# A change to a kernel

A Trainium2 kernel in raw Bass. Each change is traced through the code before it is run; then its result is given, and at the end why.

## The inputs

From the reference program:

~~~python
D_MODEL = 1024
BATCH = 1
SEQ = 128
DEPTH = 2
DEC_BATCH = 1
DEC_SEQ = 512
PAST_LEN = 128
GRID_W = 64
WIN_H = 8
WIN_W = 16
H_A = 8
HD_A = 64
A_WIDTH = H_A * HD_A
H_B = 4
HD_B = 128
B_WIDTH = H_B * HD_B
D_FF = 2816
N_MOD = 9
CHUNK = 128
Q_BLOCK = 128
ROPE_THETA = 10000.0
EPS = 1e-6
IN_COLS = 3 * A_WIDTH + 4 * B_WIDTH + 4 * H_B + 2 * D_MODEL
kernel_name = "hybrid_natten_mlstm_diffusion_step"
_drawn_inputs = setup_inputs
def setup_inputs(seed: int = 0) -> dict:
    key = jax.random.key(seed)
    ks = jax.random.split(key, 32)
    nrm = lambda k, shape, s=1.0: jax.random.normal(k, shape, jnp.float32) * s
    b_gates = jnp.concatenate([
        nrm(ks[24], (DEPTH, H_B), 0.1),
        3.0 + nrm(ks[25], (DEPTH, H_B), 0.5),
        nrm(ks[26], (DEPTH, H_B), 0.1),
        3.0 + nrm(ks[27], (DEPTH, H_B), 0.5)], axis=-1)
    return {
        "x_prompt": nrm(ks[0], (BATCH, SEQ, D_MODEL)),
        "x_sample": nrm(ks[1], (DEC_BATCH, DEC_SEQ, D_MODEL)),
        "cache_k": nrm(ks[2], (DEC_BATCH, DEPTH, PAST_LEN, H_A, HD_A)),
        "cache_v": nrm(ks[3], (DEC_BATCH, DEPTH, PAST_LEN, H_A, HD_A)),
        "state_C": nrm(ks[4], (DEC_BATCH, DEPTH, 2, H_B, HD_B, HD_B), 0.1),
        "state_n": nrm(ks[5], (DEC_BATCH, DEPTH, 2, H_B, HD_B), 0.3),
        "state_m": nrm(ks[6], (DEC_BATCH, DEPTH, 2, H_B), 0.5),
        "c": nrm(ks[7], (DEC_BATCH, D_MODEL)),
        "c_ctx": nrm(ks[8], (D_MODEL,)),
        "w_ada": nrm(ks[9], (DEPTH, D_MODEL, N_MOD * D_MODEL), D_MODEL ** -0.5),
        "b_ada": nrm(ks[10], (DEPTH, N_MOD * D_MODEL), 0.02),
        "g_norm": 1.0 + nrm(ks[11], (DEPTH, 3, D_MODEL), 0.05),
        "w_up1": nrm(ks[12], (DEPTH, D_MODEL, 2 * D_FF), D_MODEL ** -0.5),
        "w_dn1": nrm(ks[13], (DEPTH, D_FF, D_MODEL), D_FF ** -0.5),
        "w_in": nrm(ks[14], (DEPTH, D_MODEL, IN_COLS), D_MODEL ** -0.5),
        "b_gates": b_gates,
        "g_qn": 1.0 + nrm(ks[15], (DEPTH, HD_A), 0.05),
        "g_kn": 1.0 + nrm(ks[16], (DEPTH, HD_A), 0.05),
        "rpb": nrm(ks[17], (DEPTH, H_A, 2 * WIN_H - 1, 2 * WIN_W - 1), 0.1),
        "g_hn": 1.0 + nrm(ks[18], (DEPTH, B_WIDTH), 0.05),
        "w_pa": nrm(ks[19], (DEPTH, A_WIDTH, D_MODEL), A_WIDTH ** -0.5),
        "w_pb": nrm(ks[20], (DEPTH, B_WIDTH, D_MODEL), B_WIDTH ** -0.5),
        "w_o": nrm(ks[21], (DEPTH, D_MODEL, D_MODEL), D_MODEL ** -0.5),
        "w_up2": nrm(ks[22], (DEPTH, D_MODEL, 2 * D_FF), D_MODEL ** -0.5),
        "w_dn2": nrm(ks[23], (DEPTH, D_FF, D_MODEL), D_FF ** -0.5),
    }
def setup_inputs(seed=0):
    import zlib
    import numpy as np
    out = dict(_drawn_inputs(seed))
    spreads = {}
    factors = {'state_C': 4.77, 'state_n': 4.484, 'state_m': 8.0, 'g_qn': 8.0, 'rpb': 8.0, 'g_hn': 4.675}
    for name, (base, spread) in spreads.items():
        noise = np.random.default_rng([zlib.crc32(name.encode()), seed]).standard_normal(out[name].shape)
        drawn = base * np.exp(spread * noise) if base else spread * noise
        out[name] = __import__('jax').numpy.asarray(drawn.astype(out[name].dtype))
    for name, factor in factors.items():
        out[name] = (out[name] * factor).astype(out[name].dtype)
    return out
~~~

## The kernel

This version passes the check below. Parts that the changes do not touch are left out, as marked.

~~~python
from contextlib import ExitStack
import concourse.bass as bass
from concourse import mybir
F32 = mybir.dt.float32
F32R = mybir.dt.float32r
ACT = mybir.ActivationFunctionType
ALU = mybir.AluOpType
AX_X = mybir.AxisListType.X
P = 128
D_MODEL = 1024
KT = D_MODEL // P
DEPTH = 2
GRID_W = 64
NLAT = 512
NCTX = 128
NTOK = NLAT + NCTX
ROWS = NLAT // GRID_W
H_A, HD_A = 8, 64
H_B, HD_B = 4, 128
# ... lines 20 to 22 left out
T1 = 384
T2 = NTOK - T1
R1 = T1 // GRID_W
CH = NTOK // P
LCH = NLAT // P
FF_PARTS = (8, 8, 6)
assert sum(FF_PARTS) * P == D_FF
VW = HD_B + 1
ROWP = 36
# ... lines 32 to 36 left out
C_ID, C_SEL, C_ON, C_ROT, C_MASK, C_RESET = 0, 128, 256, 384, 512, 768
# ... lines 38 to 42 left out
ROW_STEPS, ROW_ABS, ROW_M = 18, 1, 8
NUM_FWD, NUM_BWD = 9, 10
NUM_STEPS = H_B * (NUM_FWD + NUM_BWD)
JOBS = N_MOD // 3
JOB_W = 3 * D_MODEL
# ... lines 48 to 55 stand in the diff
X_UPD = 2 * 3 * KT + KT
X_IN = 16
H_TILES = 4 * KT
def build(nc, io):
# ... lines 60 to 75 stand in the diff
        cond = sb("cond", [P, KT, 2])
        job_par = sb("job_par", [P, JOBS * DEPTH * (JOB_T + KT)])
        mod = sb("mod", [P, N_MOD * KT, 2])
# ... lines 79 to 83 left out
        def area(at, *shape):
            n = 1
            for s in shape:
                n *= s
            a = pool[:, at:at + n]
            if len(shape) == 2:
                return a.rearrange("p (a b) -> p a b", b=shape[1])
            if len(shape) == 3:
                return a.rearrange("p (a b c) -> p a b c", b=shape[1], c=shape[2])
            return a
# ... lines 94 to 97 left out
        qkv = area(0, 12, NTOK)
# ... lines 99 to 105 left out
        wt, st, hnum = area(5120, NTOK), area(5760, NTOK), area(6400, CH, VW)
        c_out = area(7045, 2, VW)
        v_aug = area(7680, CH, H_B, VW)
# ... lines 109 to 111 left out
        num, kw = area(15380, CH, VW), area(16025, CH, P)
        col = area(16665, 4, CH * ROWP)
        row_gate, row_m_rel = area(17408, NTOK), area(18048, NTOK)
        row_exp, row_lf, row_b, row_m = (area(12820 + i * NTOK, NTOK) for i in range(4))
        row_g, row_a, row_w = area(15380, NTOK), area(16020, NTOK), area(18688, NTOK)
# ... lines 117 to 123 stand in the diff
        head_sel = const[:, C_SEL:C_SEL + P].rearrange("p (t r) -> p t r", r=16)
        mean_ones = const[:, C_ON:C_ON + P]
        rot = const[:, C_ROT:C_ROT + P]
        mask = const[:, C_MASK:C_MASK + 2 * P].rearrange("p (a b) -> p a b", b=P)
        reset = const[:, C_RESET:C_RESET + NTOK]
        mprev, dec = small[:, 0:8], small[:, 8:48].rearrange("p (a b) -> p a b", b=CH)
        hss, den = small[:, 48:68], small[:, 68:73]
        gcols = col.rearrange("p k (c r) -> p k c r", r=ROWP)
        bank = [ctx.enter_context(nc.psum_tensor(f"pair{b}", [P, 3, 512], F32)) for b in range(2)]
# ... lines 133 to 138 stand in the diff
            return bank[b][:, 2, :].rearrange("p (a b) -> p a b", b=T2)
        def by_column(ap):
            return ap.rearrange("p (c r) -> p r c", r=ROWS)
# ... lines 142 to 149 left out
        lo_ready = [sem("lo_ready0"), sem("lo_ready1")]
        strip_done = [sem("strip_done0"), sem("strip_done1")]
        taken = [sem("taken0"), sem("taken1")]
# ... lines 153 to 160 left out
        h_scaled, h_hi_ready, h_lo_ready = (sem(s) for s in ("h_scaled", "h_hi_ready", "h_lo_ready"))
# ... lines 162 to 175 left out
        row_step, row_act = sem("row_step"), sem("row_act")
        cols_done, cols_ready = sem("cols_done"), sem("cols_ready")
        c_in = [sem("c_in0"), sem("c_in1")]
        kq_done, mb_done, mb_taken, wt_ready, st_ready, kw_ready, upd_done = (sem(s) for s in (
            "kq_done", "mb_done", "mb_taken", "wt_ready", "st_ready", "kw_ready", "upd_done"))
        intra_done, inter_done, c_step, num_step = sem("intra_done"), sem("inter_done"), sem("c_step"), sem("num_step")
# ... lines 182 to 195 stand in the diff
        def filled(l, pair):
            return l * PAIRS + pair + 2
        def ada_steps(l, j):
# ... lines 199 to 213 left out
        def settle(eng):
            eng.sem_inc(settled, 1)
        block = ctx.enter_context(nc.Block())
        @block.sync
        def _(sp):
            for s in range(2):
                sp.sem_inc(raw_free[s], 1)
            def load(s, l, use, src):
                sp.wait_ge(raw_free[s], l * SPLITS[s] + use + 1)
                sp.dma_start(w_raw[:, s, 0:src.shape[-1]], src).then_inc(landed[s], 16)
# ... lines 224 to 256 left out
            with sp.Fori(0, DEPTH) as l:
# ... lines 258 to 263 left out
                sp.wait_ge(mods, l * (3 * JOBS) + 9)
                for h in range(H_A):
                    if h >= 2:
                        sp.wait_ge(s_taken, l * NUNIT + (h - 1) * CH)
                    sp.dma_start(bias[:, 3 * (h % 2):3 * (h % 2) + 3, :],
                                 io["bias"][bass.ds(l, 1), h].rearrange("a p k n -> p (a k) n")
                                 ).then_inc(bias_in[h % 2], 16)
                with sp.Fori(1, INB_PAIRS) as i:
# ... lines 272 to 285 stand in the diff
                ffn(l, (F2 + 1, F2), io["up2"], io["dn2a"], io["dn2b"], (2,))
            sp.wait_ge(x_upd, X_IN + DEPTH * X_UPD)
            sp.dma_start(io["y"], x[:]).then_inc(out_done, 16)
            sp.wait_ge(out_done, 16)
            sp.wait_ge(kv_out, DEPTH * 32)
            sp.wait_ge(cout_out, DEPTH * 8 * 16)
            sp.wait_ge(m_out, DEPTH * 32)
        @block.gpsimd
        def _(po):
            def split_lo(s, l, n):
                po.wait_ge(hi_ready[s], l * SPLITS[s] + n + 1)
                nc.gpsimd.tensor_tensor(w_lo[:, s, :], w_raw[:, s, :], w_hi[:, s, :].bitcast(F32),
                                        ALU.subtract).then_inc(lo_ready[s], 1)
                po.wait_ge(lo_ready[s], l * SPLITS[s] + n + 1)
                po.sem_inc(raw_free[s], 1)
            with po.Fori(0, DEPTH) as l:
# ... lines 302 to 311 left out
                po.dma_start(io["new_v"][bass.ds(l, 1)].rearrange("a p f t -> p (a f) t"),
                             qkv[:, 8:12, NLAT:NTOK]).then_inc(kv_out, 16)
                for s in range(2):
                    split_lo(s, l, INB + 1 - s)
                po.wait_ge(at_done, (l + 1) * CH)
                settle(po)
                po.dma_start(pool[:, 10260:10260 + NTOK + NLAT], io["rope"]).then_inc(rope_in, 16)
                with po.Fori(1, INB_PAIRS) as i:
# ... lines 320 to 350 stand in the diff
        @block.scalar
        def _(ac):
            ac.dma_start(const[:], io["const"]).then_inc(const_in, 16)
            ac.dma_start(cond[:], io["cond"]).then_inc(const_in, 16)
            ac.dma_start(job_par[:], io["job_par"]).then_inc(const_in, 16)
            ac.dma_start(x[:], io["x"]).then_inc(x_upd, X_IN)
            for s in range(2):
                ac.sem_inc(strip_done[s], 1)
# ... lines 359 to 361 left out
            def split_hi(s, l, n):
                ac.wait_ge(strip_done[s], l * SPLITS[s] + n + 1)
                ac.wait_ge(landed[s], (l * SPLITS[s] + n) * 16 + 16)
                nc.scalar.activation(w_hi[:, s, :], w_raw[:, s, :], ACT.Copy).then_inc(hi_ready[s], 1)
# ... lines 366 to 429 left out
            with ac.Fori(0, DEPTH) as l:
# ... lines 431 to 489 left out
                nc.scalar.activation(col[:, 1, :], m1[:, 180:360], ACT.Exp).then_inc(cols_ready, 1)
                nc.scalar.activation(small[:, 8:48], m1[:, 360:400], ACT.Exp).then_inc(cols_ready, 1)
                nc.scalar.activation(col[:, 2, :], m2[:, 0:180], ACT.Exp).then_inc(cols_ready, 1)
                nc.scalar.activation(col[:, 3, :], m2[:, 180:360], ACT.Exp, scale=-1.0).then_inc(cols_ready, 1)
                ac.wait_ge(cols_ready, l * 5 + 5)
                for n in range(2 * H_B):
                    h, back = n // 2, n % 2
                    ac.wait_ge(mb_taken, (l * 8 + n + 1) * 2)
# ... lines 498 to 507 stand in the diff
                    ac.wait_ge(strip_done[1], filled(l, OB + p))
                    nc.scalar.activation(ob_sig[:, 2 * p:2 * p + 2, 0:T1], piece1(p), ACT.Sigmoid).then_inc(ob_done, 1)
                    nc.scalar.activation(ob_sig[:, 2 * p:2 * p + 2, T1:NTOK], piece2(p), ACT.Sigmoid)\
                        .then_inc(taken[p], 1)
                    ac.wait_ge(taken[p], fills(l, OB + p) + 1)
                    for t in range(2 * p, 2 * p + 2):
                        nc.scalar.activation(ob_sig[:, t, :], ob_sig[:, t, :], ACT.Copy,
# ... lines 515 to 534 stand in the diff
        @block.tensor
        def _(pe):
            def passes(s, k, t, out1, out2, xh, xl, begin, end, shared=False):
                w = slice(k * P, (k + 1) * P)
                for j, (a, b) in enumerate(((w_hi, xh), (w_hi, xl), (w_lo, xh))):
                    first, last = begin and j == 0, end and j == 2
                    nc.tensor.matmul(out1, a[:, s, w], b[:, t, 0:T1], start=first, stop=last)
                    mm = nc.tensor.matmul(out2, a[:, s, w], b[:, t, T1:NTOK], start=first and not (shared and s == 1),
                                          stop=last and not (shared and s == 0))
                return mm
            def strip(s, l, n, out1, out2, xh, xl, tiles):
                pe.wait_ge(lo_ready[s], l * SPLITS[s] + n + 1)
                for k, t in enumerate(tiles):
                    mm = passes(s, k, t, out1, out2, xh, xl, k == 0, k == len(tiles) - 1)
                mm.then_inc(strip_done[s], 1)
            def pair(l, at, pos, xh, xl, tiles, ready=None, extra=0, q=0, tiles1=None):
                b = at % 2
                pe.wait_ge(taken[b], q + fills(l, at))
                out = [(bank[b][:, s, 0:T1], bank[b][:, 2, s * T2:(s + 1) * T2]) for s in range(2)]
                before = [q * 2 + (at + (extra if s == 0 else 0)) for s in range(2)]
                if ready is None:
                    for s in range(2):
                        strip(s, l, before[s], *out[s], xh, xl, tiles1 if s and tiles1 else tiles)
                    return
                for s in range(2):
                    pe.wait_ge(lo_ready[s], l * SPLITS[s] + before[s] + 1)
                for k in tiles:
                    pe.wait_ge(h_lo_ready, ready + (k + 1))
                    for s in range(2):
                        mm = passes(s, k, k, *out[s], xh, xl, k == 0, k == len(tiles) - 1, True)
                        if k == len(tiles) - 1:
                            mm.then_inc(strip_done[s], 1)
# ... lines 567 to 612 left out
            with pe.Fori(0, DEPTH) as l:
# ... lines 614 to 679 left out
                def weighted(u):
# ... lines 681 to 688 left out
                    for j in js:
                        mm = nc.tensor.matmul(pb[:, 1 + u % 2, 0:HD_A], p_t[:, u % 2, j * P:(j + 1) * P], values[j],
# ... lines 691 to 700 left out
                for c in range(CH):
                    if c >= 2:
                        pe.wait_ge(at_lo, l * CH + c - 1)
                    for f in range(4):
                        mm = nc.tensor.transpose(pa[:, c % 2, f * P:(f + 1) * P], att[:, c, f * P:(f + 1) * P], ident)
# ... lines 706 to 713 stand in the diff
                    nc.tensor.matmul(pa[:, t % 2, :], rot, qkv[:, t, 0:NLAT], start=True, stop=True)\
                        .then_inc(rot_done, 1)
                pe.wait_ge(rope_step, l * 24 + 24)
                for c in range(CH):
                    if c >= 2:
                        pe.wait_ge(kt_taken, l * CH + c - 1)
                    for h in range(H_B):
                        mm = nc.tensor.transpose((pa[:, 2, :], pb[:, 0, :])[c % 2][:, h * P:(h + 1) * P],
                                                 qkv[:, 4 + h, c * P:(c + 1) * P], ident)
                    mm.then_inc(kt_done, 1)
                for c in range(CH):
                    if c >= 2:
                        pe.wait_ge(va_taken, l * CH + c - 1)
                    for h in range(H_B):
                        mm = nc.tensor.transpose((pb[:, 1, :], pb[:, 2, :])[c % 2][:, h * P:(h + 1) * P],
# ... lines 729 to 732 left out
                rows = slice(0, ROWP)
                for out, pairs_ in ((m1, (row_g, row_a)), (m2, (row_w, row_m))):
                    for j, r in enumerate(pairs_):
                        for c in range(CH):
                            at = (j * CH + c) * ROWP
                            mm = nc.tensor.transpose(out[:, at:at + ROWP], r[rows, c * P:(c + 1) * P],
                                                     ident[rows, 0:ROWP])
                    if out is m1:
                        for n in range(2 * H_B):
                            e = P - 1 if n % 2 == 0 else 0
                            pick = ident[rows, row_of(n):row_of(n) + 1].broadcast_to([ROWP, P])
                            ends = row_a[rows, :].rearrange("p (c t) -> p c t", t=P)[:, :, e]
                            mm = nc.tensor.matmul(m1[:, 360 + n * CH:360 + (n + 1) * CH], pick, ends, start=True, stop=True)
                    mm.then_inc(cols_done, 1)
                pe.wait_ge(kt_taken, l * CH + CH)
# ... lines 748 to 753 stand in the diff
                    rest = 1 if n % 2 == 0 else 0
                    if n >= 1:
                        pe.wait_ge(num_step, steps_before(l, n - 1) + 5)
                        pe.wait_ge(cout_ready, g)
                    if n % 2 == 0:
                        for c in range(CH):
                            cc = slice(c * P, (c + 1) * P)
                            out = pa[:, 0, cc] if c < LCH else pa[:, 1, 0:P]
                            mm = nc.tensor.matmul(out, qkv[:, 4 + h, cc], qkv[:, h, cc], start=True, stop=True)
# ... lines 763 to 791 stand in the diff
                    pair(l, OB + p, p, h_hi, h_lo, range(KT), None, 1)
                pe.wait_ge(hb_step, l * 3 + 3)
                for c in range(CH):
                    if c >= 2:
                        pe.wait_ge(ht_prod, l * CH + c - 1)
# ... lines 797 to 806 stand in the diff
        @block.vector
        def _(dv):
            dv.sem_inc(g_lo_ready, 2)
            dv.sem_inc(ty_step, 1)
# ... lines 811 to 940 left out
            with dv.Fori(0, DEPTH) as l:
# ... lines 942 to 1006 left out
                with dv.Fori(0, INB_PAIRS // 2) as q:
                    for b in range(2):
                        dv.wait_ge(strip_done[1], q * 2 + filled(l, INB + b))
                        nc.vector.tensor_copy(qkv[:, bass.ds(q * 4 + 2 * b, 2), 0:T1], piece1(b))
                        nc.vector.tensor_copy(qkv[:, bass.ds(q * 4 + 2 * b, 2), T1:NTOK], piece2(b)).then_inc(taken[b], 1)
                dv.wait_ge(rope_in, l * 16 + 16)
                for t in range(8):
                    r, sc = l * 24 + 3 * t, 1.0 if t < 4 else HD_B ** -0.5
                    dv.wait_ge(rot_done, l * 8 + t + 1)
                    if t >= 2:
                        dv.wait_ge(rope_step, r - 3)
# ... lines 1018 to 1025 stand in the diff
                    nc.vector.tensor_tensor(qkv[:, t, 0:NLAT], qkv[:, t, 0:NLAT], rtmp[:, t % 2, :], ALU.add)\
                        .then_inc(rope_step, 1)
                dv.wait_ge(rope_step, l * 24 + 24)
                at = [l * ROW_STEPS]
                def step(ins):
                    ins.then_inc(row_step, 1)
                    at[0] = at[0] + 1
                    dv.wait_ge(row_step, at[0])
# ... lines 1034 to 1064 left out
                step(v.tensor_tensor(chunks(row_w[r0, :]), chunks(row_g[r0, :]),
                                     chunks(row_m_rel[r0, :])[:, :, P - 1:P].broadcast_to([ROWP, CH, P]), ALU.subtract))
                step(v.tensor_tensor(chunks(row_w[rb, :]), chunks(row_g[rb, :]),
# ... lines 1068 to 1084 stand in the diff
                                    gcols[:, 2, :, r:r + 1].broadcast_to([P, CH, P]), ALU.mult).then_inc(kw_ready, 1)
                    dv.wait_ge(upd_done, g + 1)
                    dv.wait_ge(c_in[n % 2], (l * 4 + n // 2) * 16 + 16)
                    for j in range(3):
                        if j >= 1:
                            dv.wait_ge(c_step, g * 3 + j)
                        v.scalar_tensor_tensor(c_seq[n % 2][:, j + 1, :], c_seq[n % 2][:, j, :], dec[:, n, order[j]:order[j] + 1],
                                               m1[:, j * VW:(j + 1) * VW], ALU.mult, ALU.add).then_inc(c_step, 1)
# ... lines 1093 to 1096 left out
                    v.tensor_tensor(st[:, 0:NLAT], wt[:, 0:NLAT], pa[:, 0, :], ALU.mult).then_inc(st_ready, 1)
                    v.tensor_tensor(st[:, NLAT:NTOK], wt[:, NLAT:NTOK], pa[:, 1, 0:P], ALU.mult).then_inc(st_ready, 1)
                    s0 = steps_before(l, n)
                    dv.wait_ge(intra_done, g + 1)
                    dv.wait_ge(inter_done, g + 1)
# ... lines 1102 to 1121 stand in the diff
                    dv.wait_ge(num_step, s0 + 6)
                    v.tensor_tensor(den, den, num[:, :, HD_B], ALU.max).then_inc(num_step, 1)
                    dv.wait_ge(num_step, s0 + 7)
                    v.reciprocal(den, den).then_inc(num_step, 1)
                    dv.wait_ge(num_step, s0 + 8)
                    out = hb[:, :, h * P:(h + 1) * P] if back == 0 else hnum[:, :, 0:HD_B]
                    if n == 0:
                        dv.wait_ge(m_out, l * 32 + 32)
                    v.tensor_tensor(out, num[:, :, 0:HD_B], den[:, :, None].broadcast_to([P, CH, HD_B]), ALU.mult)\
                        .then_inc(num_step, 1)
                    if back:
# ... lines 1133 to 1138 stand in the diff
                v.tensor_reduce(hss, pool[:, 10260:12820].rearrange("p (a b) -> p a b", b=P), AX_X, ALU.add)\
                    .then_inc(hb_step, 1)
                dv.wait_ge(hb_act, l * 2 + 2)
                hb20 = pool[:, 12820:15380].rearrange("p (a b) -> p a b", b=P)
                v.tensor_tensor(hb20, hb20, hss[:, :, None].broadcast_to([P, CH * H_B, P]), ALU.mult).then_inc(hb_step, 1)
# ... lines 1144 to 1151 stand in the diff
                    if c >= 2:
                        dv.wait_ge(ht_lo, l * CH + c - 1)
                    v.tensor_tensor(hbt[:, c % 2, :].rearrange("p (f t) -> p f t", f=4),
                                    (m1, m2)[c % 2][:, 0:512].rearrange("p (f t) -> p f t", f=4),
                                    ob_sig[:, :, c * P:(c + 1) * P], ALU.mult).then_inc(ht_prod, 1)
# ... lines 1157 to 1175 stand in the diff
def kernel(x_prompt, x_sample, cache_k, cache_v, state_C, state_n, state_m, c, c_ctx,
           w_ada, b_ada, g_norm, w_up1, w_dn1, w_in, b_gates, g_qn, g_kn, rpb, g_hn,
           w_pa, w_pb, w_o, w_up2, w_dn2):
# ... lines 1179 to 1183 left out
    def strips(w):
        w = A(w)
        l, k, n = w.shape
        return w.reshape(l, k // P, P, n // P, P).transpose(0, 3, 2, 1, 4).reshape(l, n // P, P, k)
# ... lines 1188 to 1190 left out
    def interleave(a, b):
        return np.stack([a, b], axis=2).reshape(a.shape[0], -1, *a.shape[2:])
# ... lines 1193 to 1195 left out
    def down(w):
        w, out, r = A(w), [], 0
        for n in FF_PARTS:
            out.append(strips(w[:, r:r + n * P]))
            r += n * P
        return np.concatenate(out[:2], axis=1), out[2]
# ... lines 1202 to 1208 stand in the diff
        wg[:, :, to:to + H_B] = win[:, :, aw + bw + j * H_B:aw + bw + (j + 1) * H_B]
    par = np.zeros((DEPTH, P, N_PAR), f32)
    par[:, :, P_GQK] = np.tile(A(g_qn), (1, 2))
# ... lines 1212 to 1226 left out
    pick = (np.arange(16)[:, None] == np.arange(1024)[None] // HD_A).astype(f32)
    const[:, C_ON:C_ON + P] = 1.0 / D_MODEL
    half = HD_B // 2
# ... lines 1230 to 1262 left out
    arrays = {
        "x": xs.T.reshape(KT, P, NTOK).transpose(1, 0, 2),
        "cond": np.stack([A(c)[0].reshape(KT, P).T, A(c_ctx).reshape(KT, P).T], axis=2),
        "const": const, "pick": pick, "rope": rope, "par": par, "bias": bias,
        "cache_k": A(cache_k)[0].reshape(DEPTH, P, 4, P).transpose(0, 3, 2, 1),
# ... lines 1268 to 1274 stand in the diff
            "new_c": (DEPTH, P, 2 * H_B, VW), "new_m": (DEPTH, 2, H_B, 1)}
    nc = bacc.Bacc("TRN2", target_bir_lowering=False, num_devices=1)
    io, feed = {}, {}
    for name, a in arrays.items():
        a = np.ascontiguousarray(a)
        feed[f"in_{name}"] = a
        io[name] = nc.dram_tensor(f"in_{name}", a.shape, F32, kind="ExternalInput").ap()
    for name, shape in outs.items():
        io[name] = nc.dram_tensor(f"out_{name}", shape, F32, kind="ExternalOutput").ap()
# ... lines 1284 to 1293 left out
~~~

## The check

Each version is built for the chip and then run in the instruction-level simulator with its race detector on. The run must end, and the outputs must be finite and agree with the reference within bounds. A version can fail by a data race, a semaphore race, a deadlock, NaN or inf, wrong values, a read of memory that it has not written, or a refusal by the build. The simulator fills memory that was never written with NaN and refuses most reads of bytes that still belong to an earlier tile.

## Change 1, to the kernel above

~~~diff
--- before.py
+++ after.py
@@ -48,8 +48,8 @@
 JOB_PARTS = JOB_W // 1024
 JOB_T = JOB_W // P
 FFN_PAIRS = D_FF // P + 3 * KT // 2
-INA_PAIRS, INB_PAIRS, OB_PAIRS, Y_PAIRS, O_PAIRS = 6, 6, 2, 2 * KT, KT // 2
-MIX_PAIRS = INA_PAIRS + INB_PAIRS + OB_PAIRS + Y_PAIRS + O_PAIRS
+INA_PAIRS, INB_PAIRS, YA_PAIRS, OB_PAIRS, YB_PAIRS, O_PAIRS = 6, 6, KT, 2, KT, KT // 2
+MIX_PAIRS = INA_PAIRS + INB_PAIRS + YA_PAIRS + OB_PAIRS + YB_PAIRS + O_PAIRS
 PAIRS = 2 * FFN_PAIRS + MIX_PAIRS
 SPLITS = (PAIRS + 1, PAIRS)
 BUF = PAIRS // 2
@@ -60,16 +60,22 @@
     with ExitStack() as ctx:
         def sb(name, shape, dt=F32):
             return ctx.enter_context(nc.sbuf_tensor(name, shape, dt))
+        def shared(name, shape):
+            with nc.sbuf_tensor(name + "32", shape, F32) as scratch:
+                pass
+            return sb(name, shape, F32R), scratch
         def sem(name):
             return ctx.enter_context(nc.semaphore(name))
         x = sb("x", [P, KT, NTOK])
         h_hi = sb("h_hi", [P, KT, NTOK], F32R)
         h_lo = sb("h_lo", [P, KT, NTOK], F32R)
-        g_hi = sb("g_hi", [P, 8, NTOK], F32R)
-        g_lo = sb("g_lo", [P, 8, NTOK], F32R)
+        g_hi, g_hi32 = shared("g_hi", [P, 8, NTOK])
+        g_lo, g_lo32 = shared("g_lo", [P, 8, NTOK])
         w_raw = sb("w_raw", [P, 2, 1024])
         w_hi = sb("w_hi", [P, 2, 1024], F32R)
         w_lo = sb("w_lo", [P, 2, 1024], F32R)
+        with nc.sbuf_tensor("b_hi", [P, H_B, NTOK], F32R) as b_hi, nc.sbuf_tensor("b_lo", [P, H_B, NTOK], F32R) as b_lo:
+            pass
         pool = sb("pool", [P, 19328])
         const = sb("const", [P, N_CONST])
         par = sb("par", [P, N_PAR])
@@ -117,7 +123,7 @@
         rtmp = area(12820, 2, NLAT)
         c_seq = [area(17408, LCH, VW), area(18688, LCH, VW)]
         hsq = area(10260, CH, 512)
-        ob_sig, y = area(0, H_B, NTOK), area(2560, KT, NTOK)
+        ob_sig = area(5120, H_B, NTOK)
         br_sig, ty = area(7680, 2, NTOK), area(8960, 2, NTOK)
         hbt = area(10260, 2, 512)
         ident, one = const[:, C_ID:C_ID + P], const[:, C_ONE:C_ONE + 1]
@@ -133,6 +139,8 @@
         m1 = ctx.enter_context(nc.psum_tensor("m1", [P, 512], F32))
         m2 = ctx.enter_context(nc.psum_tensor("m2", [P, 512], F32))
         pa, pb = bank
+        def y(d):
+            return (g_hi32 if d < 4 else g_lo32)[:, 4 + d % 4, :]
         def piece1(b):
             return bank[b][:, 0:2, 0:T1]
         def piece2(b):
@@ -182,14 +190,15 @@
         cout_ready, cout_out, m_out = sem("cout_ready"), sem("cout_out"), sem("m_out")
         hb_step, hb_act = sem("hb_step"), sem("hb_act")
         ht_done, ht_prod, ht_hi, ht_lo = (sem(s) for s in ("ht_done", "ht_prod", "ht_hi", "ht_lo"))
-        ob_done, br_done, ty_step = sem("ob_done"), sem("br_done"), sem("ty_step")
+        ob_done, ga_done, br_done, ty_step = sem("ob_done"), sem("ga_done"), sem("br_done"), sem("ty_step")
         out_done = sem("out_done")
         F1 = 0
         INA = FFN_PAIRS
         INB = INA + INA_PAIRS
-        OB = INB + INB_PAIRS
-        YS = OB + OB_PAIRS
-        OS = YS + Y_PAIRS
+        YA = INB + INB_PAIRS
+        OB = YA + YA_PAIRS
+        YB = OB + OB_PAIRS
+        OS = YB + YB_PAIRS
         F2 = OS + O_PAIRS
         def fills(l, pair):
             return l * BUF + pair // 2 + 1
@@ -272,14 +281,13 @@
                     for s in range(2):
                         load(s, l, INB + 1 - s + i,
                              io["w_in"][l, bass.ds(i * 2 + 12 + s, 1), :, :].rearrange("a p n -> p (a n)"))
+                def gated(first, gate_strips, out_strips):
+                    with sp.Fori(0, KT) as d:
+                        load(0, l, d + (first + 1), io["w_in"][l, bass.ds(d + gate_strips, 1), :, :].rearrange("a p n -> p (a n)"))
+                        load(1, l, d + first, io["w_pab"][l, bass.ds(d + out_strips, 1), :, :].rearrange("a p n -> p (a n)"))
+                gated(YA, 28, 0)
                 stream(l, OB_PAIRS, (OB + 1, OB), io["w_in"][:, 24:28])
-                with sp.Fori(0, KT) as d:
-                    for s in range(2):
-                        load(s, l, d * 2 + (YS + 1 - s),
-                             io["w_in"][l, bass.ds(d * 2 + 28 + s, 1), :, :].rearrange("a p n -> p (a n)"))
-                    for s in range(2):
-                        load(s, l, d * 2 + (YS + 2 - s),
-                             io["w_pab"][l, bass.ds(d * 2 + s, 1), :, :].rearrange("a p n -> p (a n)"))
+                gated(YB, 28 + KT, KT)
                 stream(l, O_PAIRS, (OS + 1, OS), io["w_o"])
                 sp.wait_ge(ht_lo, (l + 1) * CH)
                 settle(sp)
@@ -320,31 +328,35 @@
                     for s in range(2):
                         split_lo(s, l, i + INB + 1 - s)
                 for s in range(2):
-                    split_lo(s, l, OB + 1 - s)
+                    split_lo(s, l, YA + 1 - s)
                 po.wait_ge(row_step, l * ROW_STEPS + ROW_M)
                 settle(po)
                 po.dma_start(io["new_m"][bass.ds(l, 1), 0].rearrange("a h o -> (a h) o"),
                              row_m[0:H_B, NTOK - 1:NTOK]).then_inc(m_out, 16)
                 po.dma_start(io["new_m"][bass.ds(l, 1), 1].rearrange("a h o -> (a h) o"),
                              row_m[32:32 + H_B, NLAT:NLAT + 1]).then_inc(m_out, 16)
-                for n in range(2 * H_B):
-                    if n < 2:
-                        po.wait_ge(cols_done, (l + 1) * 2)
-                        po.wait_ge(row_step, (l + 1) * ROW_STEPS)
-                    else:
-                        po.wait_ge(inter_done, l * 8 + n - 1)
+                po.wait_ge(cols_done, (l + 1) * 2)
+                po.wait_ge(row_step, (l + 1) * ROW_STEPS)
+                def load_state(n):
                     settle(po)
                     po.dma_start(c_seq[n % 2][:, 0:1, :], io["state_c"][bass.ds(l, 1), :, n, :]
                                  .rearrange("a p n -> p a n")).then_inc(c_in[n % 2], 16)
+                def store_state(n):
+                    po.wait_ge(cout_ready, l * 8 + n + 1)
+                    settle(po)
+                    po.dma_start(io["new_c"][bass.ds(l, 1), :, n, :].rearrange("a p n -> p a n"),
+                                 c_out[:, n % 2:n % 2 + 1, :]).then_inc(cout_out, 16)
+                load_state(0)
+                load_state(1)
+                for n in range(2 * H_B):
+                    if 1 <= n < 2 * H_B - 1:
+                        po.wait_ge(inter_done, l * 8 + n)
+                        load_state(n + 1)
                     if n >= 1:
-                        po.wait_ge(cout_ready, l * 8 + n)
-                        settle(po)
-                        po.dma_start(io["new_c"][bass.ds(l, 1), :, n - 1, :].rearrange("a p n -> p a n"),
-                                     c_out[:, (n - 1) % 2:(n - 1) % 2 + 1, :]).then_inc(cout_out, 16)
-                po.wait_ge(cout_ready, l * 8 + 8)
-                settle(po)
-                po.dma_start(io["new_c"][bass.ds(l, 1), :, 7, :].rearrange("a p n -> p a n"),
-                             c_out[:, 1:2, :]).then_inc(cout_out, 16)
+                        store_state(n - 1)
+                    for s in range(2):
+                        split_lo(s, l, YA + n + 2 - s)
+                store_state(2 * H_B - 1)
                 with po.Fori(1, PAIRS - OB) as i:
                     for s in range(2):
                         split_lo(s, l, i + OB + 1 - s)
@@ -498,10 +510,16 @@
                     for c in range(CH):
                         nc.scalar.activation(wt[:, c * P:(c + 1) * P], wt[:, c * P:(c + 1) * P], ACT.Exp, scale=-1.0,
                                              bias=gcols[:, 0, c, 32 * back + h:32 * back + h + 1]).then_inc(wt_ready, 1)
+                    ac.wait_ge(strip_done[0], l * SPLITS[0] + (YA + n + 3))
+                    nc.scalar.activation(y(n)[:, 0:T1], pb[:, 0, 0:T1], ACT.Sigmoid)
+                    nc.scalar.activation(y(n)[:, T1:NTOK], pb[:, 2, 0:T2], ACT.Sigmoid).then_inc(ga_done, 1)
+                    for s in range(2):
+                        split_hi(s, l, YA + n + 1 + 1 - s)
                 ac.wait_ge(hb_step, l * 3 + 2)
                 nc.scalar.activation(hss, hss, ACT.Ln, scale=1.0 / HD_B, bias=eps).then_inc(hb_act, 1)
                 ac.wait_ge(hb_act, l * 2 + 1)
                 nc.scalar.activation(hss, hss, ACT.Exp, scale=-0.5).then_inc(hb_act, 1)
+                ac.wait_ge(cout_out, (l + 1) * 2 * H_B * 16)
                 for p in range(OB_PAIRS):
                     for s in range(2):
                         split_hi(s, l, OB + p + 1 + 1 - s)
@@ -515,20 +533,19 @@
                                              scale=par[:, P_GHN + t:P_GHN + t + 1]).then_inc(ob_done, 1)
                 for c in range(CH):
                     ac.wait_ge(ht_prod, l * CH + c + 1)
-                    nc.scalar.activation(g_hi[:, 4:8, c * P:(c + 1) * P],
+                    nc.scalar.activation(b_hi[:, :, c * P:(c + 1) * P],
                                          hbt[:, c % 2, :].rearrange("p (f t) -> p f t", f=4), ACT.Copy).then_inc(ht_hi, 1)
-                with ac.Fori(0, KT) as d:
-                    for s in range(2):
-                        split_hi(s, l, d * 2 + (YS + 1 + 1 - s))
-                    ac.wait_ge(strip_done[1], d * 2 + filled(l, YS))
-                    ac.wait_ge(taken[1], d + fills(l, YS + 1))
-                    nc.scalar.activation(br_sig[:, :, 0:T1], piece1(0), ACT.Sigmoid).then_inc(br_done, 1)
-                    nc.scalar.activation(br_sig[:, :, T1:NTOK], piece2(0), ACT.Sigmoid).then_inc(taken[0], 1)
-                    for s in range(2):
-                        split_hi(s, l, d * 2 + (YS + 2 + 1 - s))
+                with ac.Fori(0, KT // 2) as q:
+                    for b in range(2):
+                        ac.wait_ge(strip_done[0], q * 2 + (l * SPLITS[0] + (YB + b + 3)))
+                        ac.wait_ge(ty_step, (q * 2 + l * KT) * 2 + (2 * b + 1))
+                        nc.scalar.activation(br_sig[:, b, 0:T1], bank[b][:, 0, 0:T1], ACT.Sigmoid)
+                        nc.scalar.activation(br_sig[:, b, T1:NTOK], bank[b][:, 2, 0:T2], ACT.Sigmoid).then_inc(br_done, 1)
+                        for s in range(2):
+                            split_hi(s, l, q * 2 + (YB + b + 1 + 1 - s))
                 for k in range(KT):
-                    ac.wait_ge(ty_step, (l * KT + k + 1) * 2 + 1)
-                    nc.scalar.activation(h_hi[:, k, :], y[:, k, :], ACT.Copy).then_inc(h_hi_ready, 1)
+                    ac.wait_ge(ty_step, (l * KT + KT) * 2 + 1)
+                    nc.scalar.activation(h_hi[:, k, :], y(k), ACT.Copy).then_inc(h_hi_ready, 1)
                 last_pairs(l, (OS + 2, OS + 1), l * 3 + 2, l * X_UPD + X_IN + 3 * KT)
                 norm(l, 2)
                 ffn(l, F2, 1, 1, True)
@@ -706,8 +723,8 @@
                     mm.then_inc(at_done, 1)
                 pe.wait_ge(at_lo, l * CH + CH)
                 pairs(l, INB, INB_PAIRS, h_hi, h_lo, range(KT), None, 1)
-                pe.wait_ge(taken[0], fills(l, OB - 2) + 1)
-                pe.wait_ge(taken[1], fills(l, OB - 1) + 1)
+                pe.wait_ge(taken[0], fills(l, YA - 2) + 1)
+                pe.wait_ge(taken[1], fills(l, YA - 1) + 1)
                 for t in range(8):
                     if t >= 2:
                         pe.wait_ge(rope_step, l * 24 + 3 * (t - 2) + 1)
@@ -748,6 +765,22 @@
                 pe.wait_ge(va_taken, l * CH + CH)
                 pe.wait_ge(ones_set, l + 1)
                 pe.wait_ge(cols_ready, l * 5 + 5)
+                def ya_gate(n, ks):
+                    if ks[0] == 0:
+                        pe.wait_ge(lo_ready[0], l * SPLITS[0] + (YA + n + 2))
+                        if n >= 1:
+                            pe.wait_ge(ga_done, l * KT + n)
+                        settle(pe)
+                    for k in ks:
+                        mm = passes(0, k, k, pb[:, 0, 0:T1], pb[:, 2, 0:T2], h_hi, h_lo, k == 0, k == KT - 1)
+                    if ks[-1] == KT - 1:
+                        mm.then_inc(strip_done[0], 1)
+                def ya_out(n):
+                    at = YA + n
+                    if n >= 1:
+                        pe.wait_ge(taken[(at - 1) % 2], fills(l, at - 1) + 1)
+                    strip(1, l, at, pb[:, 1, 0:T1], pb[:, 2, T2:2 * T2], g_hi, g_lo, range(4))
+                inter = pa[:, 2, 0:3 * VW]
                 for n in range(2 * H_B):
                     h, g = n // 2, l * 8 + n
                     order = range(LCH) if n % 2 == 0 else range(LCH - 1, -1, -1)
@@ -763,29 +796,32 @@
                         mm.then_inc(kq_done, 1)
                     pick = ident[rows, row_of(n):row_of(n) + 1].broadcast_to([ROWP, P])
                     nc.tensor.matmul(pa[:, 2, :], pick, row_m_rel[rows, 0:NLAT], start=True, stop=True)
-                    nc.tensor.matmul(pb[:, 0, 0:P], pick, row_m_rel[rows, NLAT:NTOK], start=True, stop=True)\
+                    nc.tensor.matmul(pa[:, 1, P:2 * P], pick, row_m_rel[rows, NLAT:NTOK], start=True, stop=True)\
                         .then_inc(mb_done, 1)
+                    ya_gate(n, range(0, KT // 2))
                     pe.wait_ge(kw_ready, g + 1)
                     for j, c in enumerate(order[0:3]):
                         nc.tensor.matmul(m1[:, j * VW:(j + 1) * VW], kw[:, c, :], v_aug[:, c, h, :], start=True, stop=True)
-                    nc.tensor.matmul(pb[:, 2, 2 * VW:3 * VW], kw[:, LCH, :], v_aug[:, LCH, h, :], start=True, stop=True)\
+                    nc.tensor.matmul(m2[:, 2 * VW:3 * VW], kw[:, LCH, :], v_aug[:, LCH, h, :], start=True, stop=True)\
                         .then_inc(upd_done, 1)
                     pe.wait_ge(c_in[n % 2], (l * 4 + n // 2) * 16 + 16)
+                    c0 = order[0]
+                    nc.tensor.matmul(pa[:, 1, 2 * P:2 * P + VW], qkv[:, h, c0 * P:(c0 + 1) * P], c_seq[n % 2][:, 0, :],
+                                     start=True, stop=True)
+                    ya_gate(n, range(KT // 2, KT))
                     pe.wait_ge(mb_taken, g * 2 + 2)
-                    c0 = order[0]
-                    nc.tensor.matmul(pb[:, 0, P:P + VW], qkv[:, h, c0 * P:(c0 + 1) * P], c_seq[n % 2][:, 0, :],
-                                     start=True, stop=True)
+                    pe.wait_ge(c_step, g * 3 + 3)
                     pe.wait_ge(st_ready, g * 2 + 2)
                     for c in range(CH):
-                        out = pb[:, 1, c * VW:(c + 1) * VW] if c < 3 else pb[:, 2, (c - 3) * VW:(c - 2) * VW]
+                        out = m1[:, c * VW:(c + 1) * VW] if c < 3 else m2[:, (c - 3) * VW:(c - 2) * VW]
                         mm = nc.tensor.matmul(out, st[:, c * P:(c + 1) * P], v_aug[:, c, h, :], start=True, stop=True)
                     mm.then_inc(intra_done, 1)
                     for j in range(1, LCH):
                         c = order[j]
-                        pe.wait_ge(c_step, g * 3 + j)
-                        mm = nc.tensor.matmul(m2[:, (c - rest) * VW:(c - rest + 1) * VW], qkv[:, h, c * P:(c + 1) * P],
+                        mm = nc.tensor.matmul(inter[:, (c - rest) * VW:(c - rest + 1) * VW], qkv[:, h, c * P:(c + 1) * P],
                                               c_seq[n % 2][:, j, :], start=True, stop=True)
                     mm.then_inc(inter_done, 1)
+                    ya_out(n)
                 pe.wait_ge(num_step, l * NUM_STEPS + NUM_STEPS)
                 pe.wait_ge(cout_ready, l * 8 + 8)
                 for p in range(OB_PAIRS):
@@ -797,10 +833,12 @@
                     for f in range(H_B):
                         mm = nc.tensor.transpose((m1, m2)[c % 2][:, f * P:(f + 1) * P], hb[:, c, f * P:(f + 1) * P], ident)
                     mm.then_inc(ht_done, 1)
-                with pe.Fori(0, KT) as d:
-                    pair(l, YS, 0, h_hi, h_lo, range(KT), None, 1, d)
-                    pe.wait_ge(ht_lo, l * CH + CH)
-                    pair(l, YS + 1, 1, g_hi, g_lo, range(4), None, 1, d, tiles1=range(4, 8))
+                with pe.Fori(0, KT // 2) as q:
+                    for b in range(2):
+                        pe.wait_ge(taken[b], q + fills(l, YB + b))
+                        strip(0, l, q * 2 + (YB + b + 1), bank[b][:, 0, 0:T1], bank[b][:, 2, 0:T2], h_hi, h_lo, range(KT))
+                        pe.wait_ge(ht_lo, l * CH + CH)
+                        strip(1, l, q * 2 + (YB + b), bank[b][:, 1, 0:T1], bank[b][:, 2, T2:2 * T2], b_hi, b_lo, range(4))
                 pairs(l, OS, O_PAIRS, h_hi, h_lo, range(KT), l * H_TILES + 2 * KT, 1)
                 norm(l, 2)
                 ffn(l, F2, 1, 1, (2,))
@@ -1018,8 +1056,8 @@
                     nc.vector.scalar_tensor_tensor(rtmp[:, t % 2, :], pa[:, t % 2, :], sc, sin, ALU.mult, ALU.mult)\
                         .then_inc(rope_step, 1)
                     if t == 0:
-                        dv.wait_ge(taken[0], fills(l, OB - 2) + 1)
-                        dv.wait_ge(taken[1], fills(l, OB - 1) + 1)
+                        dv.wait_ge(taken[0], fills(l, YA - 2) + 1)
+                        dv.wait_ge(taken[1], fills(l, YA - 1) + 1)
                     nc.vector.scalar_tensor_tensor(qkv[:, t, :], qkv[:, t, :], sc, cos, ALU.mult, ALU.mult)\
                         .then_inc(rope_step, 1)
                     dv.wait_ge(rope_step, r + 2)
@@ -1068,17 +1106,25 @@
                                      chunks(row_m_rel[rb, :])[:, :, 0:1].broadcast_to([ROWP - 32, CH, P]), ALU.subtract))
                 dv.wait_ge(kt_taken, l * CH + CH)
                 dv.wait_ge(cols_ready, l * 5 + 5)
+                def ya(n):
+                    dv.wait_ge(strip_done[1], filled(l, YA + n))
+                    dv.wait_ge(ga_done, l * KT + n + 1)
+                    v.tensor_tensor(y(n)[:, 0:T1], y(n)[:, 0:T1], pb[:, 1, 0:T1], ALU.mult)
+                    v.tensor_tensor(y(n)[:, T1:NTOK], y(n)[:, T1:NTOK], pb[:, 2, T2:2 * T2], ALU.mult)\
+                        .then_inc(taken[(YA + n) % 2], 1)
                 for n in range(2 * H_B):
                     h, back, g, r = n // 2, n % 2, l * 8 + n, row_of(n)
                     order = range(LCH) if back == 0 else range(LCH - 1, -1, -1)
                     rest = 1 - back
                     mk = mask[:, back:back + 1, :]
+                    if n >= 1:
+                        ya(n - 1)
                     dv.wait_ge(mb_done, g + 1)
                     if n >= 1:
                         dv.wait_ge(st_ready, g * 2)
                     v.tensor_tensor(chunks(wt[:, 0:NLAT]), chunks(pa[:, 2, :]), mk.broadcast_to([P, LCH, P]), ALU.add)\
                         .then_inc(mb_taken, 1)
-                    v.tensor_tensor(wt[:, NLAT:NTOK], pb[:, 0, 0:P], mask[:, back, :], ALU.add).then_inc(mb_taken, 1)
+                    v.tensor_tensor(wt[:, NLAT:NTOK], pa[:, 1, P:2 * P], mask[:, back, :], ALU.add).then_inc(mb_taken, 1)
                     if n >= 1:
                         dv.wait_ge(upd_done, g)
                     v.tensor_tensor(kw, k_tok[:, :, h * P:(h + 1) * P],
@@ -1102,20 +1148,20 @@
                     if n >= 1:
                         dv.wait_ge(num_step, s0)
                     c0 = order[0]
-                    v.tensor_tensor(num[:, rest:rest + 3, :], m2[:, 0:3 * VW].rearrange("p (c d) -> p c d", d=VW),
+                    v.tensor_tensor(num[:, rest:rest + 3, :], pa[:, 2, 0:3 * VW].rearrange("p (c d) -> p c d", d=VW),
                                     gcols[:, 1, rest:rest + 3, r:r + 1].broadcast_to([P, 3, VW]), ALU.mult).then_inc(num_step, 1)
-                    v.tensor_scalar(num[:, c0, :], pb[:, 0, P:P + VW], gcols[:, 1, c0, r:r + 1], None, ALU.mult)\
+                    v.tensor_scalar(num[:, c0, :], pa[:, 1, 2 * P:2 * P + VW], gcols[:, 1, c0, r:r + 1], None, ALU.mult)\
                         .then_inc(num_step, 1)
                     dv.wait_ge(num_step, s0 + 2)
-                    v.tensor_tensor(num[:, 0:3, :], num[:, 0:3, :], pb[:, 1, 0:3 * VW].rearrange("p (c d) -> p c d", d=VW),
+                    v.tensor_tensor(num[:, 0:3, :], num[:, 0:3, :], m1[:, 0:3 * VW].rearrange("p (c d) -> p c d", d=VW),
                                     ALU.add).then_inc(num_step, 1)
-                    v.tensor_tensor(num[:, 3, :], num[:, 3, :], pb[:, 2, 0:VW], ALU.add).then_inc(num_step, 1)
-                    v.tensor_copy(num[:, LCH, :], pb[:, 2, VW:2 * VW]).then_inc(num_step, 1)
+                    v.tensor_tensor(num[:, 3, :], num[:, 3, :], m2[:, 0:VW], ALU.add).then_inc(num_step, 1)
+                    v.tensor_copy(num[:, LCH, :], m2[:, VW:2 * VW]).then_inc(num_step, 1)
                     if n >= 2:
                         dv.wait_ge(cout_out, (g - 1) * 16)
                     else:
                         dv.wait_ge(ones_set, l + 1)
-                    v.tensor_copy(c_out[:, n % 2, :], pb[:, 2, 2 * VW:3 * VW]).then_inc(cout_ready, 1)
+                    v.tensor_copy(c_out[:, n % 2, :], m2[:, 2 * VW:3 * VW]).then_inc(cout_ready, 1)
                     dv.wait_ge(num_step, s0 + 5)
                     v.scalar_tensor_tensor(den, num[:, :, HD_B], -1.0, gcols[:, 3, :, r], ALU.mult, ALU.max)\
                         .then_inc(num_step, 1)
@@ -1133,6 +1179,7 @@
                         dv.wait_ge(num_step, s0 + 9)
                         hh = hb[:, :, h * P:(h + 1) * P]
                         v.tensor_tensor(hh, hh, out, ALU.add).then_inc(num_step, 1)
+                ya(2 * H_B - 1)
                 dv.wait_ge(num_step, l * NUM_STEPS + NUM_STEPS)
                 v.tensor_tensor(hsq, hb, hb, ALU.mult).then_inc(hb_step, 1)
                 dv.wait_ge(hb_step, l * 3 + 1)
@@ -1144,8 +1191,8 @@
                 dv.wait_ge(hb_step, l * 3 + 3)
                 def h_low(c):
                     dv.wait_ge(ht_hi, l * CH + c + 1)
-                    v.tensor_tensor(g_lo[:, 4:8, c * P:(c + 1) * P], hbt[:, c % 2, :].rearrange("p (f t) -> p f t", f=4),
-                                    g_hi[:, 4:8, c * P:(c + 1) * P].bitcast(F32), ALU.subtract).then_inc(ht_lo, 1)
+                    v.tensor_tensor(b_lo[:, :, c * P:(c + 1) * P], hbt[:, c % 2, :].rearrange("p (f t) -> p f t", f=4),
+                                    b_hi[:, :, c * P:(c + 1) * P].bitcast(F32), ALU.subtract).then_inc(ht_lo, 1)
                 dv.wait_ge(ob_done, l * 6 + 6)
                 for c in range(CH):
                     dv.wait_ge(ht_done, l * CH + c + 1)
@@ -1157,19 +1204,22 @@
                     if c >= 1:
                         h_low(c - 1)
                 h_low(CH - 1)
-                dv.wait_ge(cout_out, (l + 1) * 2 * H_B * 16)
-                settle(dv)
-                with dv.Fori(0, KT) as d:
-                    dv.wait_ge(strip_done[1], d * 2 + filled(l, YS + 1))
-                    dv.wait_ge(taken[0], d + fills(l, YS) + 1)
-                    dv.wait_ge(ty_step, (l * KT + d) * 2 + 1)
-                    v.tensor_tensor(ty[:, :, 0:T1], piece1(1), br_sig[:, :, 0:T1], ALU.mult).then_inc(ty_step, 1)
-                    v.tensor_tensor(ty[:, :, T1:NTOK], piece2(1), br_sig[:, :, T1:NTOK], ALU.mult).then_inc(taken[1], 1)
-                    dv.wait_ge(taken[1], d + (fills(l, YS + 1) + 1))
-                    v.tensor_tensor(y[:, bass.ds(d, 1), :], ty[:, 0:1, :], ty[:, 1:2, :], ALU.add).then_inc(ty_step, 1)
+                for half, mem in enumerate((g_hi32, g_lo32)):
+                    settle(dv)
+                    with dv.Fori(0, 2) as q:
+                        for b in range(2):
+                            at, ys = half * 4 + b, mem[:, bass.ds(q * 2 + (4 + b), 1), :]
+                            dv.wait_ge(strip_done[1], q * 2 + filled(l, YB + at))
+                            dv.wait_ge(br_done, q * 2 + (l * KT + (at + 1)))
+                            dv.wait_ge(ty_step, (q * 2 + l * KT) * 2 + (2 * at + 1))
+                            v.tensor_tensor(ty[:, b, 0:T1], bank[b][:, 1, 0:T1], br_sig[:, b, 0:T1], ALU.mult).then_inc(ty_step, 1)
+                            v.tensor_tensor(ty[:, b, T1:NTOK], bank[b][:, 2, T2:2 * T2], br_sig[:, b, T1:NTOK], ALU.mult)\
+                                .then_inc(taken[b], 1)
+                            dv.wait_ge(taken[b], q + (fills(l, YB + at) + 1))
+                            v.tensor_tensor(ys, ys, ty[:, b:b + 1, :], ALU.add).then_inc(ty_step, 1)
                 for k in range(KT):
                     dv.wait_ge(h_hi_ready, l * H_TILES + 2 * KT + k + 1)
-                    v.tensor_tensor(h_lo[:, k, :], y[:, k, :], h_hi[:, k, :].bitcast(F32), ALU.subtract).then_inc(h_lo_ready, 1)
+                    v.tensor_tensor(h_lo[:, k, :], y(k), h_hi[:, k, :].bitcast(F32), ALU.subtract).then_inc(h_lo_ready, 1)
                 add_pairs(l, OS, l * X_UPD + (X_IN + 3 * KT), 1, l * 3 + 2)
                 norm(l, 2)
                 ffn(l, F2, 1, (2,))
@@ -1202,7 +1252,7 @@
     win = A(w_in)
     aw, bw = 3 * H_A * HD_A, 4 * H_B * HD_B
     s_main, s_br = strips(win[:, :, :aw + bw]), strips(win[:, :, aw + bw + 4 * H_B:])
-    w_in_s = np.concatenate([s_main, interleave(s_br[:, :KT], s_br[:, KT:])], axis=1)
+    w_in_s = np.concatenate([s_main, s_br], axis=1)
     gate_at = [(0, 0), (FROW, 1), (32, 2), (FROW + 32, 3)]
     wg = np.zeros((DEPTH, D_MODEL, P), f32)
     for to, j in gate_at:
@@ -1268,7 +1318,7 @@
         "cache_v": A(cache_v)[0].reshape(DEPTH, P, H_A * HD_A),
         "state_c": state.reshape(DEPTH, P, 2 * H_B, VW),
         "w_ada": ada, "job_par": job_par, "up1": up(w_up1), "dn1a": ff1, "dn1b": ff1b, "wg": strips(wg)[:, 0],
-        "w_in": w_in_s, "w_pab": interleave(strips(w_pa), strips(w_pb)), "w_o": strips(w_o),
+        "w_in": w_in_s, "w_pab": np.concatenate([strips(w_pa), strips(w_pb)], axis=1), "w_o": strips(w_o),
         "up2": up(w_up2), "dn2a": ff2, "dn2b": ff2b,
     }
     outs = {"y": (P, KT, NTOK), "new_k": (DEPTH, P, 4, NCTX), "new_v": (DEPTH, P, 4, NCTX),
~~~

### Trace

1. The diff, in order.
   - Constants: `YA_PAIRS = 8` and `YB_PAIRS = 8` replace the 16 Y pairs. Strip counts and `PAIRS` keep their totals.
   - `shared` gives F32 names over `g_hi` and `g_lo`. `b_hi` and `b_lo` overlay the start of `pool`.
   - `ob_sig` moves to 5120, and `y` moves into tiles 4..7 of `g_hi32`/`g_lo32`.
   - Semaphore `ga_done` and indices YA and YB are new, and OB moves.
   - sync: loads in gate/out order. gpsimd: state DMAs interleaved with splits.
   - scalar: one gate sigmoid per n into `y(n)`, and `br_sig` per bank in YB.
   - tensor: gate and out strips inside the n loop use `pb`. The mLSTM products move to `pa`, `m1`, `m2`.
   - vector: `ya(n)`, moved PSUM reads, `b_lo`, and a new YB loop.
   - host: weight strips are concatenated instead of interleaved.

2. Are the indices consistent? FFN_PAIRS = 22 + 12 = 34, so INA = 34, INB = 40, YA = 46, OB = 54, YB = 56, OS = 64. The old OS was 48 + 16 = 64. All bases are even, so `at % 2` picks the expected `taken`. Gate d loads strip 28+d for YA and 36+d for YB, and the host now stores 8 then 8 in that order. `w_pab` is likewise 0..7 and 8..15. Consistent.

3. Do the overlays collide? `b_hi` takes 4*640 = 2560 floats, pool 0..2559; `b_lo` takes 2560..5119; `ob_sig` 5120..7679. The first two replace q and k, whose last matmuls precede the transposes behind `ht_done`. `ob_sig` covers `wt`, `st`, `hnum` and `c_out` (7045..7302). ACT waits `hb_step`, which follows the vector reads, and the added `ac.wait_ge(cout_out, (l + 1) * 2 * H_B * 16)` covers the DMA reads. `v_aug` begins at 7680. These close.

4. Does `y` overwrite live data? Attention products sit in `g_hi` tiles 0..3, which `range(4)` reads. Tiles 4..7 were last read by the first feed-forward's matmuls, which precede the gate strip ACT waits on. FFN2 rewrites them after matmuls that need `h_lo_ready` for every k. Closed.

5. Can the split chain deadlock? Before n = 0, gpsimd splits strips 47 (s=0) and 46 (s=1). Iteration n splits 48+n and 47+n. Gate 0 needs `lo_ready[0]` of 48, index 47; gate 1 needs index 48, split in iteration 0. For n = 3, gpsimd waits `inter_done` 3 and `cout_ready` 3, both met by step 2's work. For n = 7 it waits only `cout_ready` 7 before splitting strip 55 for OB. ACT's `split_hi` for s=1 waits out strip n, which needs `taken` from `ya(n-1)`, issued at the start of vector iteration n. No cycle appears.

6. Is `c_out` safe? At n = 2 vector waits `cout_out >= (g - 1) * 16`, that is 1*16 in layer 0: state 0 was stored. `load_state(n + 1)` waits for `inter_done` n, so the old readers of that slot have finished. Counts hold. `ty_step` still gains two per d after its initial one.

7. Are the moved mLSTM banks ordered? `m1` holds updates and then intra products. The added `pe.wait_ge(c_step, g * 3 + 3)` puts the rewrite after the vector reads. `pa[:, 2]` holds the m rows until `mb_taken`, then the inter products. Both close.

8. What of `pa[:, 1]`? It has `kq` at 0:128, the picked row at 128:256, and the new c0 product at 256:385. The c0 matmul needs `kw_ready`, which follows both `wt` reads on vector's FIFO, so that pair is ordered. Vector also runs `st[:, NLAT:NTOK] = wt * pa[:, 1, 0:P]`. Its nearest printed waits on other engines' work are `upd_done`, incremented before c0, and `c_in`, a DMA. No printed increment follows c0 until the gate half, so PE's write and this read of one bank have no printed order. Lines 1093 to 1096 are left out and might add a wait, so this is only a suspicion.

9. Is `pb[:, 2]` ordered between the gate and the out strip in YA? The gate writes 0:T2 = 0:256 and the out strip 256:512, together exactly one 2 KiB bank. ACT waits `strip_done[0]` and reads `pb[:, 2, 0:T2]`, then increments `ga_done`. PE's `ya_out(n)` waits for `taken` of n-1 and `lo_ready[1]`, never `ga_done` of n. ACT may still be reading the bank when PE writes its other half.

10. The reverse direction: `ya_gate(n)` waits `ga_done` for n-1 but not `taken` for n-1. Take n = 1. Vector starts `ya(0)` once out strip 0 ends and reads `pb[:, 2, 256:512]`. PE meanwhile needs `num_step` >= 5 and `cout_ready` >= 1, increments from iteration 0 that precede `ya(0)`. It then issues kq where due and the picks, increments `mb_done`, and begins gate 1, writing `pb[:, 2, 0:256]` on all partitions. Nothing printed makes gate 1 wait for `ya(0)`; `kw_ready` comes only after the first half of the gate. The bytes are disjoint, but the bank and quadrants are shared.

11. YB repeats it with fewer intervening instructions. PE runs `strip(0, ...)` into banks 0 and 2 of pair b, increments `strip_done[0]`, then runs `strip(1, ...)` into banks 1 and 2, held only by `lo_ready[1]` and `ht_lo`. ACT, released by that `strip_done[0]`, reads `bank[b][:, 0, 0:T1]` and then `bank[b][:, 2, 0:T2]`. `br_done` is waited on only by vector. The replaced code waited for `strip_done[1]` before ACT touched either piece, so both strips were finished.

12. Does disjointness of columns excuse this? The Trainium skill's PSUM page says a TensorE write and a ScalarE or VectorE access to one bank and quadrant at the same time raise `PSUM_COLLISION`, disjoint columns included, and that protection must be by bank. Finished data does survive a later `start=True`, since only the bits are cleared, so values alone are not the trouble.

13. New operands are otherwise legal: vector ops in `ya` have one PSUM input and one SBUF input, matmul outputs stay in one bank, and no gpsimd op touches PSUM. The SBUF total does not grow, since the new names overlay old space.

14. Weighing: indices, splits, overlays and state transfers close. Steps 9, 10 and 11 leave PE writes and ACT or vector reads of one bank unordered in every layer, and in step 11 the same semaphore releases the reader as PE goes on to write. The forecast is a data race of the bank-conflict kind. The remaining doubt is whether the detector judges by bank or by bytes.

Verdict before the run: it fails with a data race (chance of passing: 33 in 100).

### Result

The version failed with a data race.

~~~text
PsumBankConflict: PSUM bank conflict (core 0): DVE READ(pair0) and the earlier PE WRITE(pair0) both use PSUM bank 1, partitions 0-31, and nothing orders them: the earlier instruction is PE instruction #5040 and engine DVE is only synchronized with PE instructions through #5039.
Prior Instruction I-7376 :  PE Matmult wait:S[c_in0]>=R[PE_tmp_7373] out=[dt.float32@pair0_set+768:[[1536, 128], [1, 129]]] in=[dt.float32@pool_set+17408:[[19328, 128], [1, 129]], dt.float32@pool_set:[[19328, 128], [1, 128]]] start_tensor_calc=True stop_tensor_calc=True tile_size=(128, 128) tile_position=(0, 0) 
Current Instruction I-12797 : DVE TensorTensor out=[dt.float32@pool_set+6272:[[19328, 128], [1, 128]]] in=[dt.float32@pool_set+5632:[[19328, 128], [1, 128]], dt.float32@pair0_set+512:[[1536, 128], [1, 128]]] op=AluOpType.mult  update:S[st_ready]++1
~~~

## Trying a fix

Step 8's suspicion is the fault: I-7376 is the `c0` matmul at `pair0_set+768`, I-12797 the second `st` product reading `pair0_set+512`. The write must follow `st_ready`, PE's existing wait. Steps 9 to 11 name the same slip in `pb[:, 2]` and `bank[b][:, 2]`; mended too.

~~~diff
--- before.py
+++ after.py
@@ -538,5 +538,5 @@
                 with ac.Fori(0, KT // 2) as q:
                     for b in range(2):
-                        ac.wait_ge(strip_done[0], q * 2 + (l * SPLITS[0] + (YB + b + 3)))
+                        ac.wait_ge(strip_done[1], q * 2 + filled(l, YB + b))
                         ac.wait_ge(ty_step, (q * 2 + l * KT) * 2 + (2 * b + 1))
                         nc.scalar.activation(br_sig[:, b, 0:T1], bank[b][:, 0, 0:T1], ACT.Sigmoid)
@@ -770,5 +770,5 @@
                         pe.wait_ge(lo_ready[0], l * SPLITS[0] + (YA + n + 2))
                         if n >= 1:
-                            pe.wait_ge(ga_done, l * KT + n)
+                            pe.wait_ge(taken[(YA + n - 1) % 2], fills(l, YA + n - 1) + 1)
                         settle(pe)
                     for k in ks:
@@ -778,6 +778,5 @@
                 def ya_out(n):
                     at = YA + n
-                    if n >= 1:
-                        pe.wait_ge(taken[(at - 1) % 2], fills(l, at - 1) + 1)
+                    pe.wait_ge(ga_done, l * KT + n + 1)
                     strip(1, l, at, pb[:, 1, 0:T1], pb[:, 2, T2:2 * T2], g_hi, g_lo, range(4))
                 inter = pa[:, 2, 0:3 * VW]
@@ -805,12 +804,12 @@
                     nc.tensor.matmul(m2[:, 2 * VW:3 * VW], kw[:, LCH, :], v_aug[:, LCH, h, :], start=True, stop=True)\
                         .then_inc(upd_done, 1)
+                    ya_gate(n, range(KT // 2, KT))
+                    pe.wait_ge(mb_taken, g * 2 + 2)
+                    pe.wait_ge(c_step, g * 3 + 3)
+                    pe.wait_ge(st_ready, g * 2 + 2)
                     pe.wait_ge(c_in[n % 2], (l * 4 + n // 2) * 16 + 16)
                     c0 = order[0]
                     nc.tensor.matmul(pa[:, 1, 2 * P:2 * P + VW], qkv[:, h, c0 * P:(c0 + 1) * P], c_seq[n % 2][:, 0, :],
                                      start=True, stop=True)
-                    ya_gate(n, range(KT // 2, KT))
-                    pe.wait_ge(mb_taken, g * 2 + 2)
-                    pe.wait_ge(c_step, g * 3 + 3)
-                    pe.wait_ge(st_ready, g * 2 + 2)
                     for c in range(CH):
                         out = m1[:, c * VW:(c + 1) * VW] if c < 3 else m2[:, (c - 3) * VW:(c - 2) * VW]
~~~

`c0` now follows both `st` reads and still precedes `intra_done`. In YA the gate waits for `ya(n-1)` and the out strip for the sigmoid; in YB the sigmoid waits for both strips. The awaited work needs only earlier PE work, so no cycle appears, and the counts match existing waits. The left-out lines and the aliased `b_hi`, `b_lo` and `g_hi32`, untested beyond this point, are the remaining risk; passing is more likely than not. Chance of passing: 73 in 100.

The patched version failed with a semaphore race.

~~~text
SemaphoreRace: DVE (I-12949) waits for semaphore $194 cout_out >= 16, which can be met by Pool (I-1250) (incremented it to 16) and also by Pool (I-1274) (incremented it to 32): on hardware the wait may pass after either.
~~~

### A second try, on top of the first

The first fault is gone: no bank conflict is reported, and a second fault that it hid now shows. At n = 2 in the first layer, `dv.wait_ge(cout_out, (g - 1) * 16)` asks for 16, meaning `store_state(0)`, likely I-1250. `store_state(1)`, likely I-1274, brings 32. Pool issues it after `inter_done` and `cout_ready` 2, which vector raises in iteration 1, before its wait in iteration 2. So the second store follows neither that wait nor the first store's completion, and sharing a queue orders no write after a write. The change's `store_state` issues each store without waiting for the one before. A wait there for `l * 8 + n` finished stores puts every increment after those counted earlier, for every n and both layers; a change of vector's count could not.

~~~diff
--- before.py
+++ after.py
@@ -344,4 +344,5 @@
                 def store_state(n):
                     po.wait_ge(cout_ready, l * 8 + n + 1)
+                    po.wait_ge(cout_out, (l * 8 + n) * 16)
                     settle(po)
                     po.dma_start(io["new_c"][bass.ds(l, 1), :, n, :].rearrange("a p n -> p a n"),
~~~

Each store now starts only after all earlier stores have completed, so a later increment of `cout_out` is ordered after the 16 counts that vector's wait needs. The first wait asks for 0 and each later one for stores already issued, so no deadlock arises. `c_in` has one semaphore per slot, and its reloads follow `inter_done`. The rest of the loop, the overlays and YB may still hide a fault. Chance of passing: 70 in 100.

The patched version passed the check.

The pass confirms both cures together, in the check only, as the patched version was not run on a chip. The YA and YB waits were tested in no run alone. Given up are, among others, the overlaps of sigmoid and out strip, of a gate and the `ya` before it, and of successive stores. "A change of vector's count could not" is false: waiting for `g * 16` would also order them, since store n needs the `cout_ready` raised after that wait.

## Why change 1 failed

The deciding rule is by bank and quadrant, in the Trainium skill's PSUM page and the message alike: a TensorE write overlapping a VectorE read raises an error and can return wrong data. In the passing kernel this product went to `pb[:, 0, P:P + VW]`, another bank, so `c0` needed no order against that read. `c_in` releases both engines and does not order one against the other.

A chip is open to this too. For this pair the overlap is probably rare, since DVE first does three `c_step` operations; not run.

The second fault has its own rule. A wait for at least a count is safe when an uncounted increment is ordered after the wait, or after the increments counted. By the Trainium skill's DMA page, a DMA's engines finish independently and the semaphore counts them, so two stores in flight on `cout_out` can fill one count together. The kernel before the change does not wait for the store just before either, and it passed. The printed difference is that it issues store `n - 1` before load `n + 1`, on whose `c_in` vector waits before its `cout_out` wait, and the change issues that store after that load. No run shows whether this order is what kept the earlier kernel clean.

The trace in hindsight. The forecast was right, but the closing step rested on other conflicts. Step 8 found the reported pair and left it "only a suspicion" because of the left-out lines; the message settles that they add no ordering wait. Steps 9, 10 and 11 name further conflicts that no run shows. The patched version has none of them: `ya_out` waits `ga_done`, `ya_gate` waits `taken`, and YB waits `strip_done[1]`.

Step 6 is false: "state 0 was stored". Stores 0 and 1 share `cout_out`, so a count of 16 can mix both; the second message shows it, and the patched version issues each store after the earlier ones have completed. Step 14's claim that the state transfers close is false for the same reason. Its doubt, bank or bytes, is settled: by bank.

To carry over. When a matmul output moves into a PSUM bank that holds other live columns, list every other engine's read or write of that bank in the same quadrants and find what orders each against the new write, ignoring column disjointness. A DMA semaphore on which both engines wait does not order them with each other. Where two DMAs in flight share a semaphore, a count short of the total of both does not tell which of them has finished.
